# A change to a kernel

A Trainium2 kernel in raw Bass. Each change is traced through the code before it is run; then its result is given, and at the end why.

## The inputs

From the reference program:

~~~python
D_MODEL = 1024
BATCH = 1
SEQ = 1024
DEPTH = 1
MEM_LEN = 256
CONV_CH = D_MODEL // 4
CONV_K = 3
DIFF_HEADS = 4
DIFF_QK_DIM = D_MODEL // 16
DIFF_V_DIM = 2 * DIFF_QK_DIM
MEM_HEADS = 4
MEM_HEAD_DIM = D_MODEL // 16
DIFF_QK_TOTAL = DIFF_HEADS * 2 * DIFF_QK_DIM
DIFF_V_TOTAL = DIFF_HEADS * DIFF_V_DIM
MEM_TOTAL = MEM_HEADS * MEM_HEAD_DIM
IN_WIDTH = 3 * CONV_CH + 2 * DIFF_QK_TOTAL + DIFF_V_TOTAL + MEM_TOTAL
MIX_WIDTH = CONV_CH + DIFF_V_TOTAL + MEM_TOTAL
IN_SPLITS = (CONV_CH, 2 * CONV_CH, 3 * CONV_CH,
             3 * CONV_CH + DIFF_QK_TOTAL,
             3 * CONV_CH + 2 * DIFF_QK_TOTAL,
             3 * CONV_CH + 2 * DIFF_QK_TOTAL + DIFF_V_TOTAL)
N_BUCKETS = 32
MAX_DISTANCE = 128
Q_BLOCK = 128
N_EXPERTS = 32
TOP_K = 4
D_EXPERT = D_MODEL
SWIGLU_ALPHA = 1.702
SWIGLU_LIMIT = 7.0
EXPERT_BLOCK = 128
EPS = 1e-5
NEG = -1e30
kernel_name = "hymba_conv_diffattn_mem_moe_block"
_drawn_inputs = setup_inputs
def setup_inputs(seed: int = 0) -> dict:
    key = jax.random.key(seed)
    ks = jax.random.split(key, 20)
    f32 = jnp.float32
    L, D = DEPTH, D_MODEL
    nrm = lambda k, shape, s: jax.random.normal(k, shape, f32) * s
    gain = lambda k, shape: 1.0 + 0.01 * jax.random.normal(k, shape, f32)
    return {
        "x": jax.random.normal(ks[0], (BATCH, SEQ, D), f32),
        "mem": jax.random.normal(ks[1], (BATCH, MEM_LEN, D), f32),
        "rel_bias": nrm(ks[2], (N_BUCKETS, DIFF_HEADS), 0.5),
        "attn_norm_g": gain(ks[3], (L, D)),
        "w_mix_in": nrm(ks[4], (L, D, IN_WIDTH), D ** -0.5),
        "conv_w": nrm(ks[5], (L, CONV_K, CONV_CH), CONV_K ** -0.5),
        "lambda_qk": nrm(ks[6], (L, 4, DIFF_QK_DIM), 0.1),
        "diff_subln_g": gain(ks[7], (L, DIFF_V_DIM)),
        "mem_norm_g": gain(ks[8], (L, D)),
        "w_mem_kv": nrm(ks[9], (L, D, 2 * MEM_TOTAL), D ** -0.5),
        "w_mix_out": nrm(ks[10], (L, MIX_WIDTH, D), MIX_WIDTH ** -0.5),
        "ffn_norm_g": gain(ks[11], (L, D)),
        "router_w": nrm(ks[12], (L, D, N_EXPERTS), D ** -0.5),
        "router_b": nrm(ks[13], (L, N_EXPERTS), 0.01),
        "w_gate_up": nrm(ks[14], (L, N_EXPERTS, D, 2 * D_EXPERT), D ** -0.5),
        "b_gate_up": nrm(ks[15], (L, N_EXPERTS, 2 * D_EXPERT), 0.01),
        "w_down": nrm(ks[16], (L, N_EXPERTS, D_EXPERT, D), D_EXPERT ** -0.5),
        "b_down": nrm(ks[17], (L, N_EXPERTS, D), 0.01),
        "final_norm_g": gain(ks[18], (D,)),
    }
def setup_inputs(seed=0):
    import zlib
    import numpy as np
    out = dict(_drawn_inputs(seed))
    spreads = {}
    factors = {'diff_subln_g': 19.639,
     'mem_norm_g': 23.475,
     'b_gate_up': 34.859,
     'b_down': 118.953,
     'final_norm_g': 193.134,
     'ffn_norm_g': 5.739,
     'router_b': 19.197}
    for name, (base, spread) in spreads.items():
        noise = np.random.default_rng([zlib.crc32(name.encode()), seed]).standard_normal(out[name].shape)
        drawn = base * np.exp(spread * noise) if base else spread * noise
        out[name] = __import__('jax').numpy.asarray(drawn.astype(out[name].dtype))
    for name, factor in factors.items():
        out[name] = (out[name] * factor).astype(out[name].dtype)
    return out
~~~

## The kernel

This version passes the check below. Parts that the changes do not touch are left out, as marked.

~~~python
import math
from contextlib import ExitStack
import numpy as np
import concourse.bass as bass
from concourse import mybir
f32 = mybir.dt.float32
f32r = mybir.dt.float32r
bf16 = mybir.dt.bfloat16
i32 = mybir.dt.int32
u32 = mybir.dt.uint32
ALU = mybir.AluOpType
ACT = mybir.ActivationFunctionType
AX = mybir.AxisListType
P = 128
D = 1024
S = 1024
KD = D // P
NT = S // P
HALF = 512
# ... lines 20 to 23 left out
UW = 256
EXPERTS = 32
TOPK = 4
# ... lines 27 to 31 left out
ALPHA = 1.702
LIMIT = 7.0
SCALE = QK ** -0.5
SLOTS = 12
PHASE1_SLOTS = 4
CAP = 256
# ... lines 38 to 40 left out
HI_SLOTS = 4
LEAD = 3
UNITS = (("g", 0, 0), ("g", 0, 1), ("u", 0, 0), ("u", 0, 1), ("g", 1, 0), ("g", 1, 1), ("u", 1, 0), ("u", 1, 1),
         ("d", 0, 0), ("d", 1, 0), ("d", 0, 1), ("d", 1, 1))
SHORT = P // 2
LIST = EXPERTS * S
LIST_PAD = P
ROWS = S + P
# ... lines 49 to 57 left out
def hymba_kernel(nc, a, out):
    ctx = ExitStack()
    with ctx:
        def sb(name, shape, dt=f32):
            return ctx.enter_context(nc.sbuf_tensor(name, shape, dt))
        def sem(name):
            return ctx.enter_context(nc.semaphore(name))
# ... lines 65 to 67 left out
        acc_d = nc.dram_tensor("residual_rows", (ROWS, D), f32, kind="Internal").ap()
        list_d = nc.dram_tensor("expert_lists", (LIST + LIST_PAD, 2), f32, kind="Internal").ap()
        with ExitStack() as early_ctx:
            def early_sb(name, shape):
                return early_ctx.enter_context(nc.sbuf_tensor(name, shape, f32r))
# ... lines 73 to 77 left out
            mem_r = early_sb("mem_there", [P, 3072])
            w_hi_r = early_sb("w_hi", [P, 2, KD * UW])
        ring = sb("weight_ring", [P, SLOTS, KD * UW])
        mixT = sb("mixT_hT", [P, KD, S])
        r_v = sb("region_v", [P, 4096])
        r_bias = sb("region_bias", [P, 4096])
        r_mem = sb("region_mem", [P, 3072])
        work = sb("work", [P, 6144])
        def final_tile(t):
            return ring[:, t // 2, D * (t % 2):D * (t % 2) + D]
        def slot(s):
            return ring[:, s, :].rearrange("p (k c) -> p k c", k=KD)
        def home(u):
            return (u + PHASE1_SLOTS) % SLOTS
        def arrived(u, it):
            before = 4 if home(u) < PHASE1_SLOTS else 0
            return it * 16 + 16 * (before + 1)
# ... lines 95 to 118 left out
        kmT = r_mem[:, 2048:2560].rearrange("p (c t) -> p c t", t=MEM)
        vm = r_mem[:, 2560:3072].rearrange("p (m n) -> p m n", m=2)
        wk = work[:, :].rearrange("p (s n) -> p s n", n=1024)
        xg = work[:, 0:BLOCKS * D].rearrange("p (b n) -> p b n", b=BLOCKS)
# ... lines 123 to 133 stand in the diff
        def w_low_part(u):
            at = home(u)
            if at < PHASE1_SLOTS:
                return w_lo_r[:, at, :]
# ... lines 138 to 141 left out
        ident = sb("ident", [P, P])
# ... lines 143 to 149 left out
        lam_in = r_mem[:, 0:4 * QK]
        lam = sb("lam", [P, 8])
        sub_g = sb("sub_g", [P, VD])
# ... lines 153 to 160 stand in the diff
        eps = sb("eps", [P, 1])
        limits = sb("limits", [P, 2])
        ssq = sb("ssq", [P, 10])
# ... lines 164 to 184 left out
        top_e = sb("top_e", [P, NT, TOPK])
# ... lines 186 to 191 left out
        iota_e = sb("iota_e", [P, EXPERTS])
        iota_ei = sb("iota_ei", [P, EXPERTS], i32)
        place = sb("place", [P, EXPERTS])
        dest_j = sb("dest_j", [P, TOPK, EXPERTS])
        dest_f = sb("dest_f", [P, NT, TOPK])
        dest_i = sb("dest_i", [P, NT, TOPK], i32)
        pay = sb("pay", [P, NT, TOPK, 2])
# ... lines 199 to 204 left out
        table_f = sb("table_f", [64, 3])
        table = sb("table", [3, 64], i32)
# ... lines 207 to 210 left out
        ps = ctx.enter_context(nc.psum_tensor("ps", [P, 8, 512], f32))
        names = (
# ... lines 213 to 215 left out
            "ms_done", "ms_max", "ms_exp", "ms_prob", "ms_turned", "ms_t_act", "ms_t_dve", "ms_av", "ms_out",
            "ds_done", "ds_read", "ds_exp", "ds_diff", "ds_turned", "ds_t_act", "ds_av", "ds_out", "ds_sq", "o_std_made",
            "e_y", "e_oT", "e_high", "e_split", "e_mix", "e_x2", "e_x2_sq", "e_xn", "e_hT", "e_hT_act", "e_hT_dve",
# ... lines 219 to 225 stand in the diff
        s = {n: sem(n) for n in names}
        s_x = [sem(f"x_in{n}") for n in range(10)]
# ... lines 228 to 233 stand in the diff
        s_final = [sem(f"final_in{n}") for n in range(NT)]
        s_fout = sem("final_out")
        s_gf = sem("final_gain_in")
        s_fsq = sem("final_std")
        s_fdone = sem("final_done")
# ... lines 239 to 255 left out
        def group_dest(g):
# ... lines 257 to 269 left out
            to, first = (qT, 3) if u < 5 else (kT, 5)
            return to[:, 2 * (u - first) + x, HALF * half:HALF * half + HALF]
        def group_source(g):
            bank = ps[:, g % 8, :]
# ... lines 274 to 313 left out
        def _(sp):
# ... lines 315 to 349 left out
            sp.dma_start(line_d[:, 0:S], line).then_inc(s["line_out"], 16)
            sp.wait_ge(s["consts_made"], 1)
            sp.dma_start(line_d[:, S:LINE], line_neg[:, :]).then_inc(s["line_out"], 16)
# ... lines 353 to 355 left out
            sp.dma_start(rows_d, bass.AP(line_d.tensor, P - 1, [[LINE, HEADS], [-1, P], [1, S]])).then_inc(s["rows_out"], 16)
# ... lines 357 to 365 left out
            def unit_source(e, u):
                side, c, half = UNITS[u]
                col = HALF * c + (D if side == "u" else 0)
                w = w_dn if side == "d" else w_gu
                return w[:, bass.ds(e, 1), 4 * half:4 * half + 4, col:col + HALF].rearrange("p e k n -> p (e k) n")
# ... lines 371 to 380 stand in the diff
            sp.wait_ge(s["ds_av"], NT * HEADS)
            sp.dma_start(ffn_g, a["ffn_norm_g"][0].partition_broadcast(P)).then_inc(s["gain_in"], 16)
            early = [u for u in range(SLOTS) if home(u) in (4, 5, 6, 7, 8, 9)]
            for i in range(NT + 1):
# ... lines 385 to 393 left out
                if i >= 1:
                    j = i - 1
                    sp.wait_ge(s["e_x2"], 2 * i)
                    sp.dma_start(acc_d[P * j:P * j + P, :], wk[:, j % 2, :]).then_inc(s["x2_out"], 16)
                    sp.wait_ge(s["e_xn"], i)
                    sp.dma_start(h_d[P * j:P * j + P, :], wk[:, 2 + j % 2, :]).then_inc(s[f"xn_out{j % 2}"], 16)
            sp.wait_ge(s["e_mix"], 2 * NT)
            sp.wait_ge(s["e_oT"], NT)
            load_biases()
            for u in range(SLOTS):
# ... lines 404 to 409 stand in the diff
            with sp.Fori(0, MAX_ITEMS // GROUP) as group:
                size_group = sp.value_load(table[2:3, bass.ds(group * GROUP + 2, 1)], min_val=0, max_val=CAP + 1)
                with sp.If(size_group > 0):
                    with sp.Fori(0, GROUP) as place_in:
                        k = group * GROUP + place_in
                        here = sp.value_load(table[2:3, bass.ds(k + 2, 1)], min_val=0, max_val=CAP + 1)
                        with sp.If(here > 0):
                            e = sp.value_load(table[0:1, bass.ds(k + 2, 1)], min_val=0, max_val=EXPERTS - 1)
                            for u in range(SLOTS):
                                sp.wait_ge(s["w_used"], k * 12 + (HI_SLOTS + u + 1))
                                sp.dma_start(unit_slot(u), unit_source(e, u)).then_inc(s_w[home(u)], 16)
            sp.wait_ge(s["all_added"], 1)
            for t in range(NT):
                sp.dma_start(final_tile(t), acc_d[P * t:P * t + P, :]).then_inc(s_final[t], 16)
                if t == 0:
                    sp.dma_start(wk[:, 5, :], a["final_norm_g"].partition_broadcast(P)).then_inc(s_gf, 16)
            for t in range(NT):
                sp.wait_ge(s_fdone, t + 1)
                sp.dma_start(out[0, P * t:P * t + P, :], final_tile(t)).then_inc(s_fout, 16)
            sp.wait_ge(s_fout, 16 * NT)
        @block.gpsimd
        def _(pool):
# ... lines 432 to 465 left out
            for i in range(NT):
# ... lines 467 to 469 left out
                for c in range(TOPK):
                    pool.indirect_dma_start(
                        list_d[:, :], bass.IndirectOffsetOnAxis(ap=dest_i[:, i, c:c + 1], axis=0),
                        pay[:, i, c, :], None).then_inc(s["listed"], 16)
            pool.wait_ge(s["listed"], 16 * NT * TOPK)
            pool.wait_ge(s["xn_out0"], 16 * NT // 2)
# ... lines 476 to 480 left out
            def gather(b, kind="full"):
                rows = rows_of(kind)
                pool.indirect_dma_start(
                    xg[rows, b, :], None, h_d[:, :],
                    bass.IndirectOffsetOnAxis(ap=idx_far.bitcast(i32)[rows, b, 0:1], axis=0)).then_inc(s_gather[b], 16)
            def scatter(b, kind="full"):
                rows = rows_of(kind)
                pool.indirect_dma_start(
                    acc_d[:, :], bass.IndirectOffsetOnAxis(ap=idx_now.bitcast(i32)[rows, b, 0:1], axis=0),
                    y_rows[rows, b, :], None, compute_op=ALU.add).then_inc(s_scatter[b], 16)
            load_list(slice(0, CAP))
            pool.wait_ge(s["idx_in"], 16)
# ... lines 493 to 498 stand in the diff
            pool.wait_ge(s["idx_moved"], 1)
            first = pool.value_load(table[1:2, 2:3], min_val=0, max_val=LIST + LIST_PAD - CAP)
            load_list(bass.ds(first, CAP))
# ... lines 502 to 506 left out
            for b in range(BLOCKS):
                pool.wait_ge(s_gather[b], 32)
# ... lines 509 to 514 stand in the diff
                    with pool.Fori(0, GROUP) as place_in:
                        it = group * GROUP + place_in
                        size_now = pool.value_load(table[2:3, bass.ds(it + 1, 1)], min_val=0, max_val=CAP + 1)
                        size_next = pool.value_load(table[2:3, bass.ds(it + 2, 1)], min_val=0, max_val=CAP + 1)
                        size_far = pool.value_load(table[2:3, bass.ds(it + 3, 1)], min_val=0, max_val=CAP + 1)
                        with pool.If(size_now > 0):
                            with pool.If(size_far > 0):
# ... lines 522 to 527 left out
                                by_second(pool, size_far, lambda kind: gather(1, kind),
                                          lambda: pool.dma_start(nothing[0:1, 0, :], ident[0:1, 0:16]).then_inc(s_gather[1], 16))
# ... lines 530 to 533 left out
                            by_second(pool, size_now, lambda kind: scatter(1, kind),
                                      lambda: pool.dma_start(nothing[0:1, 1, :], ident[0:1, 0:16]).then_inc(s_scatter[1], 16))
# ... lines 536 to 539 left out
                            with pool.If(size_next > 0):
# ... lines 541 to 545 left out
                                with pool.If(size_far > 0):
# ... lines 547 to 551 left out
                                    first = pool.value_load(table[1:2, bass.ds(it + 4, 1)], min_val=0,
# ... lines 553 to 560 left out
        def _(pe):
            def mm(o, l, r, first, last):
                return pe.matmul(o, l, r, start=first, stop=last)
# ... lines 564 to 566 left out
            def turn_tile(t, ks):
                for k in ks:
                    ins = pe.transpose(ps[:, h_bank(t // 4, k), P * (t % 4):P * (t % 4) + P], x_tile(t)[:, P * k:P * k + P], ident[:, :])
# ... lines 570 to 663 left out
            NU = NT * HEADS
# ... lines 665 to 708 left out
            def mix_quarter(i, q):
# ... lines 710 to 712 left out
                to = ps[:, 2 * (i % 2) + q // 2, UW * (q % 2):UW * (q % 2) + UW]
# ... lines 714 to 720 left out
            for i in range(NT + 1):
# ... lines 722 to 748 left out
                if i < NT:
                    mix_quarter(i, 3).then_inc(s["e_mix"], 1)
                if i >= 1:
# ... lines 752 to 754 left out
                    for b in range(j + 1):
                        last = mm(rank_place, (tri if b == j else ones_b)[:, :], chosen_b[:, b, :], b == 0, b == j)
                    last.then_inc(s["e_rank"], 1)
            pe.wait_ge(s["e_rank_read"], NT)
# ... lines 759 to 766 stand in the diff
                    for k in range(4):
                        last = pe.transpose(ps[:, bank + half, P * k:P * k + P],
                                            xg[:, b, HALF * half + P * k:HALF * half + P * k + P], ident[:, :])
# ... lines 770 to 775 left out
            def use_unit(it, u, kinds):
                side, c, half = UNITS[u]
                high = w_high_part(u).rearrange("p (k n) -> p k n", k=4)
# ... lines 779 to 783 left out
                elif u == 0:
                    for b in range(len(kinds)):
                        pe.wait_ge(s_xlow[b], it + 1)
                    pe.wait_ge(s["picked"], it + 1)
                for b, kind in enumerate(kinds):
                    bank = ps[:, out_bank(side, c, b, kinds), :]
                    if half == 0:
# ... lines 791 to 794 left out
                                pe.wait_ge(s["silu_made"] if c == 0 else s["up_read"], it * 2 + 3)
                        else:
# ... lines 797 to 810 stand in the diff
                last.then_inc(s["w_used"], 1)
            def item(it, size_next, kinds):
# ... lines 813 to 833 left out
                    pe.sem_inc(s_xturned[1], 1)
                for u in range(10, SLOTS):
# ... lines 836 to 843 stand in the diff
                size_group = pe.value_load(table[2:3, bass.ds(group * GROUP + 1, 1)], min_val=0, max_val=CAP + 1)
                with pe.If(size_group > 0):
# ... lines 846 to 853 left out
        def _(act):
            def high_part(u):
                act.wait_ge(s_w[u % PHASE1_SLOTS], 16 * (u // PHASE1_SLOTS + 1))
# ... lines 857 to 910 left out
            NU = NT * HEADS
# ... lines 912 to 919 left out
            for j in range(NU + 3):
# ... lines 921 to 940 left out
                if NU - 16 <= j < NU:
                    q, part = divmod(j - (NU - 16), 4)
                    cols = slice(HALF * part, HALF * part + HALF)
                    act.wait_ge(s_w[q], 16 * 4)
                    act.activation(w_out_hi(q)[:, cols], ring[:, q, cols], ACT.Copy).then_inc(s["wo_high"], 1)
# ... lines 946 to 949 left out
            def mix_high(i):
                if i >= 2:
                    act.wait_ge(s["e_mix"], 2 * (i - 1))
                high, _ = mix_parts(i)
                act.activation(high[:, 0:2, :], conv_b[:, :, P * i:P * i + P], ACT.Copy)
# ... lines 955 to 960 stand in the diff
                act.wait_ge(s["e_x2"], 2 * j + 2)
                act.activation(wk[:, 4, :], wk[:, j % 2, :], ACT.Square, accum_out=e_ssq[:, j:j + 1]).then_inc(s["act_chain"], 1)
                act.wait_ge(s["act_chain"], 10 + j + 1)
                act.activation(e_std[:, j:j + 1], e_ssq[:, j:j + 1], ACT.Sqrt, scale=1.0 / D, bias=eps[:, :]).then_inc(s["e_x2_sq"], 1)
                if j + 2 < NT:
                    mix_high(j + 2)
                act.wait_ge(s["e_hT"], j + 1)
# ... lines 968 to 973 stand in the diff
                    act.preload_act_table(ACT.Sqrt)
            act.preload_act_table(ACT.Sigmoid)
            act.wait_ge(s["limits_made"], 2)
            def high_unit(it, u):
                act.wait_ge(s_w[home(u)], arrived(u, it))
# ... lines 979 to 985 stand in the diff
                cols = rows_of(kind)
                for half in range(2):
                    ins = act.activation(x_split[:, 4 * half:4 * half + 4, b, 0, cols],
                                         ps[:, bank + half, :].rearrange("p (k t) -> p k t", t=P)[:, :, cols], ACT.Copy)
                ins.then_inc(s_xhigh[b], 1)
            def gate_rest(it, c, kinds):
                if "short" in kinds:
                    b = kinds.index("short")
                    act.wait_ge(s["w_used"], it * 12 + (HI_SLOTS + 4 * c + 2))
                    act.wait_ge(s["a_made"], it * 2 + (c + 1))
                    act.activation(gate_b[0:SHORT, b, :], ps[SHORT:P, out_bank("g", c, b, kinds), :], ACT.Copy).then_inc(s["rest_made"], 1)
            def up_rest(it, c, kinds):
                if "short" in kinds:
                    b = kinds.index("short")
                    act.wait_ge(s["w_used"], it * 12 + (HI_SLOTS + 4 * c + 4))
                    act.wait_ge(s["a_turned"], it * 2 + (c + 1))
                    act.activation(up_b[0:SHORT, b, :], ps[SHORT:P, out_bank("u", c, b, kinds), :], ACT.Copy).then_inc(s["rest_made"], 1)
            def sigmoids(it, c, kinds):
                act.wait_ge(s["w_used"], it * 12 + (HI_SLOTS + 4 * c + 2))
                act.wait_ge(s["a_made"], it * 2 + (c + 1))
                for b, kind in enumerate(kinds):
# ... lines 1007 to 1009 left out
                    ins = act.activation(sig_b[rows, b, :], gate_b[rows, b, :] if kind == "short" else ps[:, out_bank("g", c, b, kinds), :],
# ... lines 1011 to 1013 left out
                for b, kind in enumerate(kinds):
                    rows = rows_of(kind)
                    ins = act.activation(sig_b[rows, b, :], sig_b[rows, b, :], ACT.Sigmoid, scale=-ALPHA, bias=limits[rows, 1:2])
                ins.then_inc(s["sig_made"], 1)
            def a_high(it, c, kinds):
                act.wait_ge(s["a_turned"], it * 2 + (c + 2))
                for b, kind in enumerate(kinds):
                    cols = rows_of(kind)
                    ins = act.activation(a_split[:, 4 * c:4 * c + 4, b, 0, cols],
                                         ps[:, turn_bank(c, b), :].rearrange("p (k t) -> p k t", t=P)[:, :, cols], ACT.Copy)
                ins.then_inc(s["a_high"], 1)
            def results(it, c, kinds):
# ... lines 1026 to 1030 left out
                cols = slice(HALF * c, HALF * c + HALF)
                for b, kind in enumerate(kinds):
                    if kind == "full":
                        ins = act.activation(y_rows[:, b, cols], ps[:, out_bank("d", c, b, kinds), :], ACT.Copy, scale=idx_now[:, b, 1:2])
                    else:
                        ins = act.activation(y_rows[0:SHORT, b, cols], ps[SHORT:P, out_bank("d", c, b, kinds), :], ACT.Copy)
                ins.then_inc(s["rest_made"] if "short" in kinds else s["y_made"], 1)
            def item(it, size_next, kinds):
# ... lines 1039 to 1052 left out
                with act.If(size_next > 0):
                    x_high(0, it + 1, "full")
                high_unit(it, 10)
                high_unit(it, 11)
                a_high(it, 1, kinds)
# ... lines 1058 to 1064 stand in the diff
                    high_unit(it + 1, 2)
                for c in range(2):
                    results(it, c, kinds)
# ... lines 1068 to 1082 stand in the diff
            by_second(act, size_first, lambda kind: x_high(1, 0, kind, 2), lambda: act.sem_inc(s_xhigh[1], 1))
            with act.Fori(0, MAX_ITEMS // GROUP) as group:
                size_group = act.value_load(table[2:3, bass.ds(group * GROUP + 1, 1)], min_val=0, max_val=CAP + 1)
# ... lines 1086 to 1093 left out
            for t in range(NT):
                act.wait_ge(s_final[t], 16)
                act.activation(wk[:, 4, :], final_tile(t), ACT.Square, accum_out=e_ssq[:, t:t + 1]).then_inc(s["act_chain"], 1)
                act.wait_ge(s["act_chain"], 18 + t + 1)
                act.activation(e_std[:, t:t + 1], e_ssq[:, t:t + 1], ACT.Sqrt, scale=1.0 / D, bias=eps[:, :]).then_inc(s_fsq, 1)
        @block.vector
        def _(dve):
            chain = [0]
            def link(ins):
                chain[0] += 1
                ins.then_inc(s["dve_chain"], 1)
                dve.wait_ge(s["dve_chain"], chain[0])
# ... lines 1106 to 1112 left out
            for t in range(10):
# ... lines 1114 to 1116 left out
                if t in (3, 7):
                    half = t // 4
                    low_part(half)
                    cols = slice(HALF * half, HALF * half + HALF)
# ... lines 1121 to 1187 left out
            NU = NT * HEADS
# ... lines 1189 to 1211 left out
            for j in range(NU + 1):
# ... lines 1213 to 1217 left out
                if NU - 15 <= j <= NU:
                    q, part = divmod(j - (NU - 15), 4)
                    cols = slice(HALF * part, HALF * part + HALF)
# ... lines 1221 to 1227 left out
            def norm_heads(i):
# ... lines 1229 to 1232 left out
                dve.tensor_tensor(ov, ov, sub_g[:, :].unsqueeze(1).broadcast_to((P, HEADS, VD)), ALU.mult).then_inc(s["e_y"], 1)
# ... lines 1234 to 1237 left out
            def mix_low(i):
                dve.wait_ge(s["e_high"], i + 1)
                high, low = mix_parts(i)
                high = high.bitcast(f32)
                dve.tensor_tensor(low[:, 2:6, :], ps[:, 4, :].rearrange("p (h t) -> p h t", h=HEADS), high[:, 2:6, :], ALU.subtract)
                dve.tensor_tensor(low[:, 0:2, :], conv_b[:, :, P * i:P * i + P], high[:, 0:2, :], ALU.subtract)
                dve.tensor_tensor(low[:, 6:8, :], mixT[:, 6:8, P * i:P * i + P], high[:, 6:8, :], ALU.subtract).then_inc(s["e_split"], 1)
            norm_heads(0)
            mix_low(0)
            norm_heads(1)
# ... lines 1248 to 1258 stand in the diff
                dve.tensor_tensor(x_half, ps[:, 2 * (i % 2) + half, :], x_half, ALU.add).then_inc(s["e_x2"], 1)
            def choose(j):
                dve.wait_ge(s["e_log"], j + 1)
                dve.tensor_tensor(logits[:, :], ps[:, 7, 0:EXPERTS], router_b[:, :], ALU.add).then_inc(s["e_log_read"], 1)
# ... lines 1263 to 1268 left out
                for c in range(1, TOPK):
                    to = chosen_b[:, j, :] if c == TOPK - 1 else chosen[:, :]
                    ins = dve.scalar_tensor_tensor(out=to, in0=iota_e[:, :], scalar=top_e[:, j, c:c + 1], in1=chosen[:, :],
# ... lines 1272 to 1274 left out
                    else:
                        ins.then_inc(s["e_chosen"], 1)
# ... lines 1277 to 1279 left out
            def destinations(j):
                ranks_read(j)
                link(dve.scalar_tensor_tensor(out=place[:, :], in0=iota_e[:, :], scalar=float(S), in1=place[:, :], op0=ALU.mult, op1=ALU.add))
                for c in range(TOPK):
                    ins = dve.scalar_tensor_tensor(out=dest_j[:, c, :], in0=iota_e[:, :], scalar=top_e[:, j, c:c + 1], in1=place[:, :],
                                                   op0=ALU.is_equal, op1=ALU.mult)
# ... lines 1286 to 1291 stand in the diff
                    add_mixed(j, 1)
                if i >= 2:
                    destinations(j - 1)
                if i >= 1:
# ... lines 1296 to 1302 left out
                    dve.wait_ge(s["e_x2"], 2 * j + 2)
                    dve.scalar_tensor_tensor(out=wk[:, 2 + j % 2, :], in0=wk[:, j % 2, :], scalar=e_rstd[:, j:j + 1], in1=ffn_g,
                                             op0=ALU.mult, op1=ALU.mult).then_inc(s["e_xn"], 1)
# ... lines 1306 to 1312 left out
                if i >= 1:
                    dve.wait_ge(s["e_hT"], j + 1)
# ... lines 1315 to 1323 stand in the diff
            link(dve.tensor_copy(cnt, e0))
            link(dve.tensor_scalar(nch, cnt, float(CAP), 1.0, ALU.is_gt, ALU.add))
            for n in range(2, S // CAP):
# ... lines 1327 to 1345 left out
            link(dve.tensor_tensor(table_f[:, 0:1], t1[:, 0:1], t1[:, 5:6], ALU.mult))
            link(dve.scalar_tensor_tensor(out=t1[:, 6:7], in0=t1[:, 0:1], scalar=float(S), in1=t1[:, 6:7], op0=ALU.mult, op1=ALU.add))
            link(dve.tensor_tensor(table_f[:, 1:2], t1[:, 6:7], t1[:, 5:6], ALU.mult))
# ... lines 1349 to 1355 stand in the diff
                dve.tensor_tensor(w_low_part(u), ring[:, home(u), :], w_high_part(u).bitcast(f32), ALU.subtract)\
                    .then_inc(s["w_low_made"], 1)
            def low_place(part, kind):
                return part[:, :, 1, :] if kind == "full" else part[:, :, 0, SHORT:P]
            def x_low(b, it, kind, bank=6):
                dve.wait_ge(s_xhigh[b], it + 1)
                cols = rows_of(kind)
                for half in range(2):
                    ks = slice(4 * half, 4 * half + 4)
                    ins = dve.tensor_tensor(low_place(x_split[:, ks, b], kind),
                                            ps[:, bank + half, :].rearrange("p (k t) -> p k t", t=P)[:, :, cols],
                                            x_split[:, ks, b, 0, cols].bitcast(f32), ALU.subtract)
                ins.then_inc(s_xlow[b], 1)
            def a_low(it, c, kinds):
                dve.wait_ge(s["a_high"], it * 2 + (c + 1))
                ks = slice(4 * c, 4 * c + 4)
                for b, kind in enumerate(kinds):
                    cols = rows_of(kind)
                    ins = dve.tensor_tensor(low_place(a_split[:, ks, b], kind),
# ... lines 1375 to 1384 left out
            def products(it, c, kinds):
                dve.wait_ge(s["sig_made"], it * 2 + (c + 1))
                for b, kind in enumerate(kinds):
                    rows = rows_of(kind)
                    ins = dve.scalar_tensor_tensor(out=sig_b[rows, b, :], scalar=LIMIT, in1=sig_b[rows, b, :], op0=ALU.min, op1=ALU.mult,
# ... lines 1390 to 1396 left out
                for b, kind in enumerate(kinds):
# ... lines 1398 to 1400 left out
                    ins = dve.tensor_scalar(place, ps[:, out_bank("u", c, b, kinds), :] if kind == "full" else place, LIMIT, -LIMIT,
# ... lines 1402 to 1405 left out
                for b, kind in enumerate(kinds):
                    rows = rows_of(kind)
                    ins = dve.scalar_tensor_tensor(out=up_b[rows, b, :], in0=up_b[rows, b, :], scalar=1.0, in1=sig_b[rows, b, :],
# ... lines 1409 to 1417 left out
            def item(it, size_next, kinds):
# ... lines 1419 to 1444 left out
                if "short" not in kinds:
                    dve.sem_inc(s["sum_made"], 6)
# ... lines 1447 to 1461 stand in the diff
                    with dve.Fori(0, GROUP) as place_in:
                        it = group * GROUP + place_in
                        size_now = dve.value_load(table[2:3, bass.ds(it + 1, 1)], min_val=0, max_val=CAP + 1)
# ... lines 1465 to 1469 left out
            for t in range(NT):
                dve.wait_ge(s_fsq, t + 1)
                link(dve.reciprocal(e_rstd[:, t:t + 1], e_std[:, t:t + 1]))
                dve.scalar_tensor_tensor(out=final_tile(t), in0=final_tile(t), scalar=e_rstd[:, t:t + 1], in1=wk[:, 5, :],
                                         op0=ALU.mult, op1=ALU.mult).then_inc(s_fdone, 1)
# ... lines 1475 to 1491 left out
~~~

## The check

Each version is built for the chip and then run in the instruction-level simulator with its race detector on. The run must end, and the outputs must be finite and agree with the reference within bounds. A version can fail by a data race, a semaphore race, a deadlock, NaN or inf, wrong values, a read of memory that it has not written, or a refusal by the build. The simulator fills memory that was never written with NaN and refuses most reads of bytes that still belong to an earlier tile. The race detector takes semaphore waits and drains, with what follows from them, as order. Queue order serves between TensorE's matmuls and transposes, except in the row-tile case below; on another engine it does not order a compute instruction's write after an earlier compute instruction's read, whatever the distance. It also counts as data races, when nothing orders them, two engines on one PSUM bank and 32-partition quadrant, reads included; two matmuls from different row tiles of one tiling mode into one bank and quadrant; and two Pool instructions in which different Q7 cores both read or both write the same 16 partitions, the cores being counted from each operand's start partition. A wait on an engine's compute instruction covers its earlier compute instructions. Most reads of SBUF or PSUM bytes last written under another tensor's name are refused, padding included.

## Change 1, to the kernel above

~~~diff
--- before.py
+++ after.py
@@ -123,11 +123,12 @@
         y_rows = work[:, 2048:2048 + BLOCKS * D].rearrange("p (b n) -> p b n", b=BLOCKS)
         gate_b = work[:, 4096:5120].rearrange("p (b n) -> p b n", b=BLOCKS)
         up_b = work[:, 5120:6144].rearrange("p (b n) -> p b n", b=BLOCKS)
-        bias_at = ((0, 2 * D), (2 * EXPERTS, D))
-        bias_again = r_bias[:, D:3 * D]
-        def bias_part(region, at, part, n=1):
-            row, cols = bias_at[at]
-            return region[row + part * EXPERTS:row + (part + n) * EXPERTS, 0:cols]
+        first_rows, rest_rows, third_rows, last_rows = (slice(n * EXPERTS, n * EXPERTS + EXPERTS) for n in range(4))
+        side_cols, down_cols = slice(0, 2 * D), slice(2 * D, 3 * D)
+        side_again, down_again = r_bias[rest_rows, D:3 * D], r_bias[rest_rows, 0:D]
+        gatesT = w_hi_r[:, 1, 0:S]
+        def bias_pair(t):
+            return (2, 4, 0)[t % 3]
         sig_b = r_mem[:, 2048:3072].rearrange("p (b n) -> p b n", b=BLOCKS)
         def w_high_part(u):
             return hT_hi[:, 2 * (u % HI_SLOTS):2 * (u % HI_SLOTS) + 2, :].rearrange("p k t -> p (k t)")
@@ -153,8 +154,9 @@
         rel = sb("rel", [BUCKETS, HEADS])
         router_w = sb("router_w", [P, KD, EXPERTS])
         router_b = sb("router_b", [P, EXPERTS])
-        pick = ctx.enter_context(nc.sbuf_tensor("pick", [P, 2, EXPERTS], f32r))
-        picked = ctx.enter_context(nc.sbuf_tensor("picked", [P, 2, P + SHORT], f32r))
+        pick = ctx.enter_context(nc.sbuf_tensor("pick", [P, EXPERTS], f32r))
+        picked = ctx.enter_context(nc.sbuf_tensor("picked", [P, P + SHORT], f32r))
+        gates_all = sb("gates_all", [P, NT, EXPERTS])
         line = wk[0:HEADS, 5, :]
         line_neg = sb("line_neg", [HEADS, P])
         one_hot = r_mem[0:BUCKETS, S:2 * S]
@@ -219,7 +221,8 @@
             "e_log", "e_log_read", "e_chosen", "e_exp", "e_rank", "e_rank_read", "e_dest", "x2_out", "xn_out0",
             "listed", "lam_exp", "pool_waited", "xn_out1", "tab_f", "tab_ps", "tab_made",
             "gain_in", "idx_in", "idx_moved", "idx_kept", "all_added", "pick_made",
-            "bias_in", "bias_high", "bias_low", "picked",
+            "bias_in", "bias_blank", "bias_high", "bias_low", "picked",
+            "gates_made", "gates_turned", "gates_high", "gates_low", "down_made", "down_read",
             "w_high_made", "w_low_made", "limits_made", "below_made", "rest_made", "sum_made", "w_used", "up_read", "sig_made", "silu_made", "a_made",
             "a_turned", "a_high", "a_low", "y_made", "pe_item", "act_item", "dve_item",
         )
@@ -228,6 +231,7 @@
         s_w = [sem(f"w_in{n}") for n in range(SLOTS)]
         s_gather = [sem(f"gathered{b}") for b in range(BLOCKS)]
         s_scatter = [sem(f"scattered{b}") for b in range(BLOCKS)]
+        s_down = [sem(f"down_added{n}") for n in range(NT // 2)]
         s_xturned = [sem(f"x_turned{b}") for b in range(BLOCKS)]
         s_xhigh = [sem(f"x_high{b}") for b in range(BLOCKS)]
         s_xlow = [sem(f"x_low{b}") for b in range(BLOCKS)]
@@ -371,10 +375,10 @@
             def unit_slot(u):
                 return ring[:, home(u), :].rearrange("p (k n) -> p k n", k=4)
             def load_biases():
-                for at, name in enumerate(("b_gate_up", "b_down")):
-                    sp.dma_start(bias_part(r_mem, at, 0), a[name][0]).then_inc(s["bias_in"], 16)
-                    sp.dma_start(bias_part(r_mem, at, 1), a[name][0]).then_inc(s["bias_in"], 16)
-                    sp.dma_start(bias_part(bias_again, at, 1), a[name][0]).then_inc(s["bias_in"], 16)
+                for to in (r_mem[first_rows, down_cols], r_mem[rest_rows, down_cols], r_mem[third_rows, down_cols], down_again):
+                    sp.dma_start(to, a["b_down"][0]).then_inc(s["bias_in"], 16)
+                for to in (r_mem[first_rows, side_cols], r_mem[rest_rows, side_cols], side_again):
+                    sp.dma_start(to, a["b_gate_up"][0]).then_inc(s["bias_in"], 16)
             def load_first(u):
                 sp.dma_start(unit_slot(u), unit_source(0, u)).then_inc(s_w[home(u)], 16)
             sp.wait_ge(s["ds_diff"], NT * HEADS)
@@ -404,6 +408,8 @@
                 if u == 8:
                     for b in range(BLOCKS):
                         sp.wait_ge(s_gather[b], 16)
+                if u >= 8:
+                    sp.wait_ge(s_down[home(u)], 32)
                 if u not in early:
                     load_first(u)
             sp.wait_ge(s["tab_made"], 1)
@@ -493,6 +499,11 @@
             for b in range(BLOCKS):
                 gather(b)
             pool.tensor_copy(idx_now[:, :, :], idx_far[:, :, :]).then_inc(s["idx_moved"], 1)
+            for t in range(NT):
+                pool.wait_ge(s["down_read"], t + 1)
+                pool.indirect_dma_start(
+                    acc_d[:, :], bass.IndirectOffsetOnAxis(ap=pay.bitcast(i32)[:, t, 0, 0:1], axis=0),
+                    final_tile(t), None, compute_op=ALU.add).then_inc(s_down[t // 2], 16)
             pool.wait_ge(s["tab_made"], 1)
             for b in range(BLOCKS):
                 pool.wait_ge(s_gather[b], 16)
@@ -509,6 +520,8 @@
             pool.wait_ge(s["idx_kept"], 1)
             first = pool.value_load(table[1:2, 3:4], min_val=0, max_val=LIST + LIST_PAD - CAP)
             load_list(bass.ds(first, CAP))
+            for n in range(NT // 2):
+                pool.wait_ge(s_down[n], 32)
             with pool.Fori(0, MAX_ITEMS // GROUP) as group:
                 size_group = pool.value_load(table[2:3, bass.ds(group * GROUP + 1, 1)], min_val=0, max_val=CAP + 1)
                 with pool.If(size_group > 0):
@@ -759,8 +772,24 @@
             for b in range(NT):
                 last = mm(rank_place, ones_b[:, :], chosen_b[:, b, :], b == 0, b == NT - 1)
             last.then_inc(s["e_rank"], 1)
-            pe.wait_ge(s["tab_f"], 1)
-            pe.transpose(ps[0:3, 4, 0:64], table_f[:, :], ident[0:64, 0:64]).then_inc(s["tab_ps"], 1)
+            pe.wait_ge(s["e_x2"], 2 * NT)
+            pe.wait_ge(s["gates_made"], NT)
+            for t in range(NT):
+                last = pe.transpose(ps[first_rows, t // 4, P * (t % 4):P * (t % 4) + P], gates_all[:, t, :], ident[:, :])
+            last.then_inc(s["gates_turned"], 1)
+            pe.wait_ge(s["gates_high"], 2)
+            pe.wait_ge(s["gates_low"], 1)
+            pe.wait_ge(s["bias_low"], 1)
+            for t in range(NT):
+                if t >= 3:
+                    pe.wait_ge(s["down_read"], t - 2)
+                for c in range(2):
+                    last = mm(ps[:, bias_pair(t) + c, :], gatesT[:, P * t:P * t + P], mem_r[:, 2 * D + HALF * c:2 * D + HALF * c + HALF],
+                              True, True)
+                last.then_inc(s["down_made"], 1)
+                if t == 5:
+                    pe.wait_ge(s["tab_f"], 1)
+                    pe.transpose(ps[0:3, 6, 0:64], table_f[:, :], ident[0:64, 0:64]).then_inc(s["tab_ps"], 1)
             pe.wait_ge(s["tab_made"], 1)
             def turn_x(b, bank=6):
                 for half in range(2):
@@ -797,14 +826,14 @@
                             pe.wait_ge(s["silu_made"] if side == "g" else s["up_read"], it * 2 + (c + 1 if len(kinds) > 1 else 1))
                             if (len(kinds), b, c) in ((2, 1, 0), (1, 0, 1)):
                                 pe.wait_ge(s["y_made"], it * 2 + 1)
-                        which = 1 if side == "d" else 0
-                        row = picked[:, which, 0:P] if kind == "full" else picked[:, which, SHORT:SHORT + P]
-                        at = (D if side == "u" else 0) + HALF * c
-                        mm(bank, row, mem_r[:, at:at + HALF], True, False)
+                        if side != "d":
+                            row = picked[:, 0:P] if kind == "full" else picked[:, SHORT:SHORT + P]
+                            at = (D if side == "u" else 0) + HALF * c
+                            mm(bank, row, mem_r[:, at:at + HALF], True, False)
                     for kk in range(4):
                         k = 4 * half + kk
                         first, second = rows[:, k, b, 0, :], rows[:, k, b, 1, :]
-                        mm(bank, first, high[:, kk, :], False, False)
+                        mm(bank, first, high[:, kk, :], side == "d" and k == 0, False)
                         last = mm(bank, first, low[:, kk, :], False, kind == "short" and k == KD - 1)
                         if kind == "full":
                             last = mm(bank, second, high[:, kk, :], False, k == KD - 1)
@@ -836,8 +865,11 @@
                     use_unit(it, u, kinds)
             for b in range(BLOCKS):
                 pe.wait_ge(s_gather[b], 16)
+                if b == 1:
+                    pe.wait_ge(s["down_read"], 7)
                 turn_x(b, 6 - 4 * b)
             pe.wait_ge(s["bias_low"], 2)
+            pe.wait_ge(s["down_read"], NT)
             pe.sem_inc(s["w_used"], HI_SLOTS)
             pe.sem_inc(s["a_turned"], 1)
             with pe.Fori(0, MAX_ITEMS // GROUP) as group:
@@ -955,6 +987,9 @@
                 act.activation(high[:, 6:8, :], mixT[:, 6:8, P * i:P * i + P], ACT.Copy)
                 act.wait_ge(s["e_oT"], i + 1)
                 act.activation(high[:, 2:6, :], ps[:, 4, :].rearrange("p (h t) -> p h t", h=HEADS), ACT.Copy).then_inc(s["e_high"], 1)
+            def first_high(u):
+                act.wait_ge(s_w[home(u)], arrived(u, 0))
+                act.activation(w_high_part(u), ring[:, home(u), :], ACT.Copy).then_inc(s["w_high_made"], 1)
             for i in range(2):
                 mix_high(i)
             for j in range(NT):
@@ -968,6 +1003,10 @@
                 if j >= 1:
                     act.wait_ge(s["e_log"], j)
                 act.activation(h2T[:, 0:4, :], ps[:, 5, :].rearrange("p (k t) -> p k t", t=P), ACT.Copy).then_inc(s["e_hT_act"], 1)
+                if j == NT - 1:
+                    act.wait_ge(s["e_mix"], 2 * NT)
+                    for u in range(2):
+                        first_high(u)
                 act.wait_ge(s["e_chosen"], j + 1)
                 act.activation(top_exp[:, :], top8[:, 0:TOPK], ACT.Exp, bias=top_neg[:, :], accum_out=top_sum[:, :]).then_inc(s["e_exp"], 1)
                 if j + 1 < NT:
@@ -979,7 +1018,7 @@
                 act.wait_ge(s["w_used"], it * 12 + (u + 1))
                 act.activation(w_high_part(u), ring[:, home(u), :], ACT.Copy).then_inc(s["w_high_made"], 1)
             def pick_expert(e):
-                act.activation(picked[:, :, 0:P], pick[:, :, e].bitcast(f32).broadcast_to((P, 2, P)), ACT.Copy)\
+                act.activation(picked[:, 0:P], pick[:, e].bitcast(f32).broadcast_to((P, P)), ACT.Copy)\
                     .then_inc(s["picked"], 1)
             def x_high(b, it, kind, bank=6):
                 act.wait_ge(s_xturned[b], it + 1)
@@ -1058,7 +1097,7 @@
                 with act.If(size_next > 0):
                     high_unit(it + 1, 0)
                     expert = act.value_load(table[0:1, bass.ds(it + 2, 1)], min_val=0, max_val=EXPERTS - 1)
-                    act.wait_ge(s["w_used"], it * 12 + (HI_SLOTS + 10))
+                    act.wait_ge(s["w_used"], it * 12 + (HI_SLOTS + 7))
                     pick_expert(bass.ds(expert, 1))
                     by_second(act, size_next, lambda kind: x_high(1, it + 1, kind), lambda: act.sem_inc(s_xhigh[1], 1))
                     high_unit(it + 1, 1)
@@ -1068,15 +1107,22 @@
                 if "short" not in kinds:
                     act.sem_inc(s["rest_made"], 6)
             act.sem_inc(s["y_made"], 1)
-            act.wait_ge(s["e_mix"], 2 * NT)
-            for u in range(LEAD):
-                act.wait_ge(s_w[home(u)], arrived(u, 0))
-                act.activation(w_high_part(u), ring[:, home(u), :], ACT.Copy).then_inc(s["w_high_made"], 1)
-            act.wait_ge(s["bias_in"], 16 * 6)
-            for at in range(2):
-                act.activation(bias_part(mem_r, at, 0, 2), bias_part(r_mem, at, 0, 2), ACT.Copy).then_inc(s["bias_high"], 1)
+            first_high(2)
+            act.wait_ge(s["xn_out0"], 16 * NT // 2)
+            act.wait_ge(s["gates_turned"], 1)
+            act.activation(gatesT[first_rows, :].rearrange("p (a n) -> p a n", a=2), ps[first_rows, 0:2, :], ACT.Copy).then_inc(s["gates_high"], 1)
+            act.wait_ge(s["gates_high"], 1)
+            act.activation(gatesT[rest_rows, :], gatesT[first_rows, :].bitcast(f32), ACT.Copy).then_inc(s["gates_high"], 1)
+            act.wait_ge(s["bias_in"], 16 * 7)
+            act.wait_ge(s["bias_blank"], 2)
+            for cols in (down_cols, side_cols):
+                act.activation(mem_r[:, cols], r_mem[:, cols], ACT.Copy).then_inc(s["bias_high"], 1)
             act.wait_ge(s["pick_made"], 1)
             pick_expert(slice(0, 1))
+            for t in range(NT):
+                act.wait_ge(s["down_made"], t + 1)
+                act.activation(final_tile(t).rearrange("p (a n) -> p a n", a=2), ps[:, bias_pair(t):bias_pair(t) + 2, :], ACT.Copy)\
+                    .then_inc(s["down_read"], 1)
             x_high(0, 0, "full")
             act.wait_ge(s["tab_made"], 1)
             size_first = act.value_load(table[2:3, 1:2], min_val=0, max_val=CAP + 1)
@@ -1248,11 +1294,8 @@
             mix_low(1)
             norm_heads(2)
             dve.wait_ge(s["consts_made"], 1)
-            dve.memset(picked[:, :, P:P + SHORT].bitcast(f32), 0.0)
-            for which in range(2):
-                at = 2 * EXPERTS * which
-                ins = dve.tensor_tensor(pick[:, which, :], ident[:, at:at + EXPERTS], ident[:, at + EXPERTS:at + 2 * EXPERTS], ALU.add)
-            ins.then_inc(s["pick_made"], 1)
+            dve.memset(picked[:, P:P + SHORT].bitcast(f32), 0.0)
+            dve.tensor_tensor(pick[:, :], ident[:, 0:EXPERTS], ident[:, EXPERTS:2 * EXPERTS], ALU.add).then_inc(s["pick_made"], 1)
             def add_mixed(i, half):
                 dve.wait_ge(s["e_mix"], 2 * i + half + 1)
                 x_half = wk[:, i % 2, HALF * half:HALF * half + HALF]
@@ -1286,6 +1329,13 @@
                 link(ins)
                 link(dve.reduce_sum(dest_f[:, j, :], dest_j[:, :, :], axis=AX.X))
                 dve.tensor_copy(dest_i[:, j, :], dest_f[:, j, :]).then_inc(s["e_dest"], 1)
+            def gate_rows(j):
+                for c in range(TOPK):
+                    ins = dve.tensor_scalar(dest_j[:, c, :], iota_e[:, :], top_e[:, j, c:c + 1], pay[:, j, c, 1:2], ALU.is_equal, ALU.mult)
+                link(ins)
+                ins = dve.reduce_sum(gates_all[:, j, :], dest_j[:, :, :].rearrange("p c e -> p e c"), axis=AX.X)
+                ins.then_inc(s["gates_made"], 1)
+                dve.wait_ge(s["gates_made"], j + 1)
             for i in range(NT + 1):
                 j = i - 1
                 if i >= 1:
@@ -1315,9 +1365,22 @@
                     if j >= 1:
                         dve.wait_ge(s["e_log"], j)
                     dve.tensor_copy(h2T[:, 4:8, :], ps[:, 6, :].rearrange("p (k t) -> p k t", t=P)).then_inc(s["e_hT_dve"], 1)
+                    if j == NT - 1:
+                        dve.wait_ge(s["e_mix"], 2 * NT)
+                        dve.memset(r_mem[last_rows, down_cols], 0.0).then_inc(s["bias_blank"], 1)
+                        dve.memset(r_mem[2 * EXPERTS:P, side_cols], 0.0).then_inc(s["bias_blank"], 1)
                     choose(j)
+                    if j < NT - 1:
+                        gate_rows(j)
             destinations(NT - 1)
             ranks_read(NT)
+            gate_rows(NT - 1)
+            dve.wait_ge(s["gates_high"], 1)
+            dve.tensor_tensor(gatesT[third_rows, :].rearrange("p (a n) -> p a n", a=2), ps[first_rows, 0:2, :],
+                              gatesT[first_rows, :].bitcast(f32).rearrange("p (a n) -> p a n", a=2), ALU.subtract).then_inc(s["gates_low"], 1)
+            dve.wait_ge(s["bias_high"], 1)
+            dve.tensor_tensor(mem_r[rest_rows, down_cols], down_again, mem_r[rest_rows, down_cols].bitcast(f32), ALU.subtract)\
+                .then_inc(s["bias_low"], 1)
             cnt, nch, end, start, tmp, oh = (t32[:, n, :] for n in range(6))
             e0 = place[0:64, :]
             jj = iota_p[0:64, :]
@@ -1349,7 +1412,7 @@
             dve.scalar_tensor_tensor(out=table_f[:, 2:3], in0=t1[:, 4:5], scalar=1.0, in1=t1[:, 5:6], op0=ALU.add, op1=ALU.mult)\
                 .then_inc(s["tab_f"], 1)
             dve.wait_ge(s["tab_ps"], 1)
-            dve.tensor_copy(table[:, :], ps[0:3, 4, 0:64]).then_inc(s["tab_made"], 1)
+            dve.tensor_copy(table[:, :], ps[0:3, 6, 0:64]).then_inc(s["tab_made"], 1)
             dve.wait_ge(s["tab_made"], 1)
             def low_unit(it, u):
                 dve.wait_ge(s["w_high_made"], it * 12 + (u + 1))
@@ -1447,15 +1510,15 @@
                 dve.sem_inc(s["dve_item"], 1)
             for name in ("silu_made", "up_read", "a_made"):
                 dve.sem_inc(s[name], 1)
-            for u in range(LEAD):
-                low_unit(0, u)
-            for at in range(2):
-                dve.wait_ge(s["bias_high"], at + 1)
-                dve.tensor_tensor(bias_part(mem_r, at, 1), bias_part(bias_again, at, 1), bias_part(mem_r, at, 1).bitcast(f32),
-                                  ALU.subtract).then_inc(s["bias_low"], 1)
+            low_unit(0, 0)
+            dve.wait_ge(s["bias_high"], 2)
+            dve.tensor_tensor(mem_r[rest_rows, side_cols], side_again, mem_r[rest_rows, side_cols].bitcast(f32), ALU.subtract)\
+                .then_inc(s["bias_low"], 1)
             x_low(0, 0, "full")
             size_first = dve.value_load(table[2:3, 1:2], min_val=0, max_val=CAP + 1)
             by_second(dve, size_first, lambda kind: x_low(1, 0, kind, 2), lambda: dve.sem_inc(s_xlow[1], 1))
+            low_unit(0, 1)
+            low_unit(0, 2)
             with dve.Fori(0, MAX_ITEMS // GROUP) as group:
                 size_group = dve.value_load(table[2:3, bass.ds(group * GROUP + 1, 1)], min_val=0, max_val=CAP + 1)
                 with dve.If(size_group > 0):
~~~

### Trace

1. The hunks in order.
- Views: `bias_at` goes. Row bands of 32 partitions and `side_cols` 0:2048, `down_cols` 2048:3072 arrive, with `side_again`, `down_again`, `gatesT = w_hi_r[:, 1, 0:S]`, `bias_pair` giving banks 2, 4, 0.
- `pick` and `picked` lose an axis; `gates_all` [P, 8, 32] is new.
- Semaphores `bias_blank`, `gates_*`, `down_*` and `s_down[4]` are new.
- SP: seven bias loads; units 8 to 11 wait for `s_down`.
- Pool: eight accumulating scatters from `final_tile(t)`, then waits before the loop.
- PE: eight gate transposes (banks 0, 1), sixteen matmuls, table transpose moved from bank 4 to 6, no bias matmul for side "d", waits at `turn_x(1)` and before the loop.
- ACT: `first_high(0)` and `(1)` earlier, gate splits, bias copies, eight evacuations, `pick_expert` at unit 7.
- DVE: two memsets, `gate_rows`, `gates_low`, `bias_low` split, low units reordered.

2. Small tensors. `picked` is [P, 192] now; the full row is 0:128 and the short row 64:192, with 128:192 zeroed. `pick` selects partitions e and e+32, which hold high and low of the side bias. Rows 64:128 meet zeros in `picked`, and `mem_r[:, side_cols]` there is a copy of the memset. This part is right.

3. Dropped bias on "d". Does each group still start? `side == "d" and k == 0` starts on the first high product, when half is 0 and kk is 0. Half 1 has k of 4 and up, so it does not clear again. For "g" and "u" the bias matmul still starts the group.

4. Banks in the new PE part. Transposes write banks 0 and 1 after `e_x2` 16, so the mixing reads there are done. `gates_made` 8 comes after `ranks_read(NT)` in DVE order, so the rank bank is read by then as well. ACT reads banks 0:2, and DVE waits `gates_high` 1 before reading the same banks. PE waits for `gates_high` 2 and `gates_low` 1.
Matmuls by hand: t=0 to banks 2,3; t=1 to 4,5; t=2 to 0,1; t=3 to 2,3 after `down_read` 1; t=5 to 0,1 after 3; t=7 to 4,5 after 5. The table goes to bank 6, and `tab_made` precedes `turn_x(0)` in 6,7. `turn_x(1)` uses 2,3, last used by t=6, and `down_read` 7 covers that. No collision is left open.

5. Can these waits form a cycle? PE at t=5 waits `tab_f`; DVE reaches it after `bias_low` 1, which needs `bias_high` 1. ACT gives that after `bias_in` 112 (seven loads of 16) and `bias_blank` 2, posted by DVE before `choose(7)`. ACT's `gates_turned` needs `gates_made` 8, which DVE posts before waiting for ACT. Then ACT drains `down_made` 1 to 6 without the table. Pool's scatters need `down_read`, and SP's units 8 to 11 need `s_gather` and `s_down`, both raised by Pool. There is no cycle.

6. Ring slots. `final_tile(t)` is slot t//2, so slots 0 to 3 and homes of u=8 to 11. Each `s_down[n]` gets two scatters, 32 in all, and SP waits for 32 before refilling. The phase 1 readers of those slots ended by `e_mix` 16, which ACT waits for. That is ordered.

7. The scatter adds to `acc_d`, which SP stored under `x2_out`. The pool wait for `x2_out` is not in the printed lines (476 to 480 or elsewhere are left out), so no finding is drawn. Tiles touch disjoint rows, and the item scatters come after all `s_down` waits. Which instruction writes the gate in `pay`, and whether it is waited for before `gate_rows(j)`, is also left out.

8. `gate_rows` writes `dest_j`, which `destinations` read through a linked `reduce_sum`; its own `reduce_sum` is waited for by `gates_made` j+1. Two f32 pointer scalars share a dtype, as the Trainium skill's page on DVE scalar operands requires.

9. Where does `gatesT` lie? The early tensors are released and the same space reused: `mem_there` [P, 3072] matches `region_mem` [P, 3072], and `w_hi` follows it as `work` follows `r_mem`. So `w_hi_r[:, 1, 0:S]` is `work` columns 2048:3072, which is `wk[:, 2, :]`. ACT's new wait `act.wait_ge(s["xn_out0"], 16 * NT // 2)` before the first write says the same: only the store of `wk[:, 2, :]` raises `xn_out0`. That write after read is ordered.

10. Who writes each band of `gatesT`? `gatesT[first_rows, :]` by ACT from PSUM, partitions 0:32. `gatesT[rest_rows, :]` by ACT, 32:64. `gatesT[third_rows, :]` by DVE, 64:96. No line writes partitions 96:128.
What reads them? `mm(..., gatesT[:, P * t:P * t + P], mem_r[:, 2 * D + ...], True, True)` takes all 128 partitions as its stationary operand.

11. Do the zeros opposite make it harmless? `dve.memset(r_mem[last_rows, down_cols], 0.0)` is copied to `mem_r`, so the products from 96:128 would be zero for finite leftovers. Arithmetic is thus right. But the bytes are still read. Their last writer is `dve.scalar_tensor_tensor(out=wk[:, 2 + j % 2, :], ...)` for j=6, on all partitions, under the name `work`. Phase 1 writes to `w_hi` are older. The matmul reads them under `w_hi`, and the check refuses most reads of bytes last written under another tensor's name.

12. Could the moving operand have the same fault? `mem_r[:, cols]` is written over all 128 partitions by ACT, and the low rows by DVE, under `mem_there`. Rows 0:96 of `r_mem[:, down_cols]` come from three loads and 96:128 from the memset, so ACT reads current bytes. Only the stationary operand is exposed.

13. Remaining places. `sig_b` overlies `down_cols`, but PE waits `down_read` 8 before `w_used` opens the loop. `y_rows` overlies `gatesT`, written only in the loop. `pick_expert` after unit 7 is enough: after the sides, "d" no longer reads `picked`. `low_unit(0, 1)` and `(0, 2)` keep their `w_high_made` order. Early `first_high` depends on where `h2T` lies, which is left out.

14. Weighing. The fault of steps 10 and 11 lies on every schedule, at the first down-bias matmul (t=0). The open points of steps 7 and 13 rest on unseen lines. The placement of `w_hi` over `work` is inferred, though the sizes, order and the `xn_out0` wait agree. The forecast is a refused read of partitions 96:128 of `gatesT`.

Verdict before the run: it reads memory that it has not written, or goes out of bounds (chance of passing: 14 in 100).

### Result

The version read memory that it had not written, or went out of bounds.

~~~text
RuntimeError: Attempt to read data for sbuf tensor w_hi (id: 12) accessed memory that's potentially conflicting with
  - work (line 62, 
~~~

## Trying a fix

Steps 10 and 11 found this fault. The message names `w_hi`, the read tensor behind `gatesT`, in conflict with `work`, whose number, line 62, ends where the text is cut. The repair must write `gatesT` partitions 96:128 through `w_hi`, with finite values, before the first down-bias matmul.

~~~diff
--- before.py
+++ after.py
@@ -1377,4 +1377,5 @@
             gate_rows(NT - 1)
             dve.wait_ge(s["gates_high"], 1)
+            dve.memset(gatesT[last_rows, :].bitcast(f32), 0.0)
             dve.tensor_tensor(gatesT[third_rows, :].rearrange("p (a n) -> p a n", a=2), ps[first_rows, 0:2, :],
                               gatesT[first_rows, :].bitcast(f32).rearrange("p (a n) -> p a n", a=2), ALU.subtract).then_inc(s["gates_low"], 1)
~~~

The memset gives the fourth band its writer under `w_hi`. DVE issues it after `gates_high` 1, which ACT raises only after `xn_out0` 64, so the stores of `wk[:, 2, :]` are over; PE's wait on `gates_low` covers it as an earlier DVE instruction. No count or space changes. `picked` is cleared with the same bitcast. The remaining risk is a hidden second fault: the early `first_high`, or the scatters against `x2_out`, both resting on left-out lines. Chance of passing: 66 in 100.

The patched version passed the check.

The run confirms that the band 96:128 was the fault and that the rest of the change passes with it written; the patched version was not run on a chip. The patch gives the bytes a writer under `w_hi`, and no wait is added. With finite leftovers the products of this band are zero with or without it, so it only quiets the check and changes no sum. It gives up nothing of the change. "The repair must write `gatesT` partitions 96:128" is too strong: cutting both operands to partitions 0:96 would also remove the read, untried.

## Why change 1 failed

The rule is the check's own: most reads of bytes last written under another tensor's name are refused, this matmul's among them. Before the change the bias matmuls took their stationary operand from `picked`, a tensor of its own with every column that they read written on all partitions, so that operand lay outside the reused region; only the moving operand, `mem_r`, lay in reused space.

If `gatesT` lies over `wk[:, 2, :]`, as step 9 infers, only the checker objects: the leftovers are finite normalised rows and meet the zeros of `r_mem[last_rows, down_cols]`, copied into `mem_r`, so they add zero.

The trace in hindsight. One reason in step 13 is loose: `HI_SLOTS + 7` is reached once u = 6 is used, so the side unit u = 7 may still run. The wait is enough because u = 6 holds the last bias matmul and u = 7, with half 1, does not read `picked`.

Steps 10 and 11 decided the case and hold. Recounted: the seven bias loads give 112, the even stores give 64, t = 5 uses banks 0 and 1 after `down_read` 3, and two scatters per `s_down` give 32.

Step 9 inferred the overlap from sizes and from the `xn_out0` wait; the message confirms that `w_hi` and `work` share bytes, though not the exact columns. Step 7 left the order behind `x2_out` and the writer of `pay` open, and step 13 the place of `h2T`. The patched version changes none of these, so the check raises no objection to them; the deciding lines remain unseen.

To carry over. When an operand is assembled in partition bands inside a reused region, add up the bands last written under that tensor's name against the partitions read; for a matmul, do so on the stationary and the moving side separately. Zeros in one operand do not define the other's rows for the checker.
